# A change to a kernel

A Trainium2 kernel in Tile for eight cores. Each change is traced through the code before it is run; then its result is given, and at the end why.

## The inputs

From the reference program:

~~~python
D_MODEL = 2048
BATCH = 1
SEQ = 256
DEPTH = 1
GDN_HEADS = 8
GDN_DK = D_MODEL // 16
GDN_DV = D_MODEL // GDN_HEADS
GDN_QK = GDN_HEADS * GDN_DK
GDN_V = GDN_HEADS * GDN_DV
CONV_WIDTH = 4
RET_HEADS = 8
RET_DK = D_MODEL // 16
RET_DV = D_MODEL // RET_HEADS
RET_QK = RET_HEADS * RET_DK
RET_V = RET_HEADS * RET_DV
ROPE_BASE = 10000.0
CHUNK = 64
D_FF = ((8 * D_MODEL // 3 + 255) // 256) * 256
EPS = 1e-6
IN_SPLITS = (2 * GDN_QK + GDN_V, GDN_V, GDN_HEADS, GDN_HEADS,
             RET_QK, RET_QK, RET_V, RET_V, D_MODEL, D_MODEL)
N_IN = sum(IN_SPLITS)
kernel_name = "hybrid_gdn_retention_gated_merge"
_drawn_inputs = setup_float32
def setup_float32(seed: int = 0) -> dict:
    key = jax.random.key(0)
    ks = jax.random.split(key, 16)
    f32 = jnp.float32
    x = jax.random.normal(ks[0], (BATCH, SEQ, D_MODEL), f32)
    norm1_w = 1.0 + 0.02 * jax.random.normal(ks[1], (DEPTH, D_MODEL), f32)
    w_in = jax.random.normal(ks[2], (DEPTH, D_MODEL, N_IN), f32) * D_MODEL ** -0.5
    conv_w = jax.random.normal(ks[3], (DEPTH, CONV_WIDTH, 2 * GDN_QK + GDN_V), f32) * CONV_WIDTH ** -0.5
    a_log = jnp.log(jax.random.uniform(ks[4], (DEPTH, GDN_HEADS), f32, 1.0, 16.0))
    dt = jnp.exp(jax.random.uniform(ks[5], (DEPTH, GDN_HEADS), f32, float(np.log(1e-3)), float(np.log(1e-1))))
    dt_bias = dt + jnp.log(-jnp.expm1(-dt))
    gdn_norm_w = 1.0 + 0.02 * jax.random.normal(ks[6], (DEPTH, GDN_DV), f32)
    ret_norm_w = 1.0 + 0.02 * jax.random.normal(ks[7], (DEPTH, RET_V), f32)
    w_out = jax.random.normal(ks[8], (DEPTH, D_MODEL, D_MODEL), f32) * D_MODEL ** -0.5
    norm2_w = 1.0 + 0.02 * jax.random.normal(ks[9], (DEPTH, D_MODEL), f32)
    w_gate = jax.random.normal(ks[10], (DEPTH, D_MODEL, D_FF), f32) * D_MODEL ** -0.5
    w_up = jax.random.normal(ks[11], (DEPTH, D_MODEL, D_FF), f32) * D_MODEL ** -0.5
    w_down = jax.random.normal(ks[12], (DEPTH, D_FF, D_MODEL), f32) * D_FF ** -0.5
    norm_f_w = 1.0 + 0.02 * jax.random.normal(ks[13], (D_MODEL,), f32)
    return {"x": x, "norm1_w": norm1_w, "w_in": w_in, "conv_w": conv_w, "a_log": a_log,
            "dt_bias": dt_bias, "gdn_norm_w": gdn_norm_w, "ret_norm_w": ret_norm_w,
            "w_out": w_out, "norm2_w": norm2_w, "w_gate": w_gate, "w_up": w_up,
            "w_down": w_down, "norm_f_w": norm_f_w}
def setup_float32(seed=0):
    import zlib
    import numpy as np
    out = dict(_drawn_inputs(seed))
    spreads = {}
    factors = {'norm1_w': 3.097,
     'gdn_norm_w': 26.863,
     'ret_norm_w': 26.787,
     'norm2_w': 12.971,
     'norm_f_w': 7.703}
    for name, (base, spread) in spreads.items():
        noise = np.random.default_rng([zlib.crc32(name.encode()), seed]).standard_normal(out[name].shape)
        drawn = base * np.exp(spread * noise) if base else spread * noise
        out[name] = __import__('jax').numpy.asarray(drawn.astype(out[name].dtype))
    for name, factor in factors.items():
        out[name] = (out[name] * factor).astype(out[name].dtype)
    return out
def setup_inputs():
    return {k: jnp.asarray(v).astype(jnp.bfloat16) for k, v in setup_float32(0).items()}
~~~

## The kernel

This version passes the check below. Parts that the changes do not touch are left out, as marked.

~~~python
import heapq
from collections import deque
from contextlib import ExitStack, nullcontext
import numpy as np
import ml_dtypes
import concourse.bass as bass
import concourse.tile as tile
from concourse import mybir
BF = mybir.dt.bfloat16
F32 = mybir.dt.float32
A = mybir.AluOpType
AF = mybir.ActivationFunctionType
PE = mybir.EngineType.PE
CORES = ("core_a", "core_b", "hbm")
EPS = 1e-6
FLIGHT = 4
D = 2048
FF = 704
def input_shard_spec():
    col = (None, None, CORES)
    return {
        "w_out": col,
        "w_gate": col,
        "w_up": col,
        "w_down": col,
        "ret_norm_w": (None, CORES),
        "norm2_w": (None, CORES),
        "norm_f_w": (CORES,),
    }
# ... lines 30 to 52 left out
class Pacer:
    def __init__(self):
        self.t = 0.0
        self.jobs = deque()
        self.due = []
        self.n = 0
    def at(self, delay, fn):
        self.n += 1
        heapq.heappush(self.due, (self.t + delay, self.n, fn))
    def _due(self):
        while self.due and self.due[0][0] <= self.t:
            heapq.heappop(self.due)[2]()
    def add(self, *jobs):
        self.jobs.extend(jobs)
    def step(self):
        self._due()
        while self.jobs:
            try:
                self.t += next(self.jobs[0])
                return True
            except StopIteration:
                self.jobs.popleft()
                self._due()
        return False
    def fill(self, ns):
        end = self.t + ns
        while self.t < end and self.step():
            pass
    def until(self, cond):
        while not cond():
            if not self.step():
                if cond() or not self.due:
                    break
                t, _, fn = heapq.heappop(self.due)
                self.t = max(self.t, t)
                fn()
def kernel(tc: tile.TileContext, ins: dict, outs: list) -> None:
# ... lines 90 to 98 left out
    V, S_, P_, T = nc.vector, nc.scalar, nc.gpsimd, nc.tensor
    pace = Pacer()
# ... lines 101 to 109 left out
    ):
        mixall = [kp.tile([128, 8, 256], BF, name=f"mixall{t}") for t in range(2)]
        hall = [kp.tile([128, 8, 256], BF, name=f"hall{t}") for t in range(2)]
        hss = [kp.tile([128, 8, 2], BF, name=f"hss{t}") for t in range(2)]
        wab = kp.tile([128, 8, 32], BF, name="wab")
# ... lines 115 to 117 left out
        ) as cc:
            def gather(idx, dst, src, cc=cc, ns=3000):
                inc = cc.remote_dma_broadcast_einops(
                    dst[:], src, remote_sem=cc.sems[idx], repeat="R p f -> S p R f"
                )
                cc.wait_inc(cc.sems[idx], inc, acquire=[dst[:]], expected_ns=ns)
            rows1 = wk.tile([16, 128], BF, name="rows1")
            ident_t = wk.tile([128, 128], BF, name="ident")
# ... lines 126 to 128 left out
            xt = [wp.tile([128, D], BF, name=f"x{t}", offset=110592 + 4096 * t) for t in range(2)]
            sp_last = [None]
            def spq(dst, src):
                with tc.issue_after(sp_last[0].ins) if sp_last[0] else nullcontext():
                    sp_last[0] = nc.sync.dma_start(dst, src)
                return sp_last[0]
            def load_x(hf):
                for t in range(2):
                    (S_.dma_start if t > hf else spq)(
                        xt[t][:, hf * 1024 : (hf + 1) * 1024],
                        x[0, t * 128 : (t + 1) * 128, hf * 1024 : (hf + 1) * 1024],
                    )
            load_x(0)
            stream = []
            def bulk(dst, src, flight=4):
                d = spq(dst, src)
                if len(stream) >= flight:
                    tc.add_manual_dep(
                        d.ins,
                        stream[-flight].ins.name,
                        mybir.DependencyInfo(
                            mybir.DependencyClass.Sync, mybir.DependencyReason.DATA
                        ),
                        reason="bulk in flight",
                    )
                stream.append(d)
                return d
            pid = nc.partition_id()
            wc = wp.tile([128, 16, 768], BF, name="wc", offset=0)
            wt = wp.tile([128, 16, 1280], BF, name="wt", offset=24576)
            def load_in(dst, c0, off, n, ks=(0, 8), step=8):
                for k0 in ks:
                    bulk(
                        dst[:, k0 : k0 + step, c0 : c0 + n],
                        w_in[0, k0 * 128 : (k0 + step) * 128, bass.ds(off + pid * n, n)].rearrange(
                            "(k p) c -> p k c", p=128
                        ),
                    )
            load_in(wc, 256, 2048, 256, (0, 4), 4)
            wab_own = wk.tile([128, 2, 16], BF, name="wab_own")
# ... lines 169 to 172 left out
            alog_b = wk.tile([128, 2], BF, name="alog_b")
# ... lines 174 to 178 left out
            rows2 = wk.tile([4, 512], BF, name="rows2")
# ... lines 180 to 182 left out
            small = wk.tile([128, 256], BF, name="small")
# ... lines 184 to 187 left out
            rotab = wk.tile([128, 769], BF, name="rotab")
# ... lines 189 to 194 left out
            gw = wk.tile([128, 256], BF, name="gw")
            rw = wk.tile([128, 256], BF, name="rw")
            rows3 = wk.tile([2, 128], BF, name="rows3")
# ... lines 198 to 203 left out
            wo = wk.tile([128, 16, 256], BF, name="wo")
            for k0 in (0, 8):
                bulk(
                    wo[:, k0 : k0 + 8, :],
                    ins["w_out"][0, k0 * 128 : (k0 + 8) * 128, :].rearrange("(k p) c -> p k c", p=128),
                )
            warm = wp.tile([128, 512], BF, name="warm", offset=118784)
            V.memset(warm[:], 0.0)
            warm_ps = pd.tile([128, 512], F32, name="dps")
            for _ in range(6):
                T.matmul(warm_ps[:], warm[:, 0:128], warm[:], start=True, stop=True)
            cst = wk.tile([128, 4], F32, name="cst")
# ... lines 216 to 218 left out
            ones = wk.tile([128, 1], BF, name="ones")
# ... lines 220 to 222 left out
            def rsqrt(out_, in_, n):
                rk_i[0] = P_.tensor_tensor(out_, in_, cst[:, 0:n], A.pow)
            cols1 = wk.tile([128, 16], F32, name="cols1")
            uT = wp.tile([128, 16, 256], BF, name="uT", offset=118784)
            st = wk.tile([128, 12], F32, name="st")
            ms, rs1, hr1 = st[:, 4:6], st[:, 6:8], st[:, 8:10]
            def xhalf(hf, t):
                half = xt[t][:, hf * 1024 : (hf + 1) * 1024]
                sq = wp.tile([128, 1024], BF, name=f"sq{hf}{t}", offset=65536 + 2048 * (2 * hf + t))
                acc = st[:, 2 * hf + t : 2 * hf + t + 1]
                ts = slice(t * 128, (t + 1) * 128)
                nv = 8 if hf else 5
                tp = pm.tile([128, nv, 128], BF, name="pmt")
                ta = pd.tile([128, 8 - nv, 128], BF, name="dps") if nv < 8 else None
                if hf + t == 0:
                    rows_ps = pm.tile([128, 16], BF, name="pmt")
                    T.transpose(rows_ps[:], rows1[0:16, :], ident[0:16, 0:16])
                    V.tensor_copy(cols1[:], rows_ps[:])
                for kk in range(8):
                    o_ = tp[:, kk, :] if kk < nv else ta[:, kk - nv, :]
                    T.transpose(o_, half[:, kk * 128 : (kk + 1) * 128], ident)
                ev = V.tensor_tensor(
                    uT[:, hf * 8 : hf * 8 + nv, ts],
                    tp[:],
# ... lines 247 to 249 left out
                if hf == 0 and t:
                    with tc.issue_after(ev.ins):
                        V.tensor_tensor_reduce(sq[:], half, half, 1.0, 0.0, A.mult, A.add, acc)
                elif hf == 0:
# ... lines 254 to 262 left out
            def job_c(c0s, evacs):
                pss = [pd.tile([128, 256], F32, name="dps") for _ in c0s]
                for h4 in range(4):
                    for c0, ps in zip(c0s, pss):
                        for k in range(h4 * 4, h4 * 4 + 4):
                            T.matmul(
                                ps[:], wc[:, k, c0 : c0 + 128], uT[:, k, :], start=(k == 0), stop=(k == 15)
                            )
                            yield 131
                for ps, ev in zip(pss, evacs):
                    ev(ps)
            def job_t(t, c0, ev):
                ps = pd.tile([128, 256], F32, name="dps")
                for k in range(16):
                    T.matmul(
                        ps[:],
                        uT[:, k, t * 128 : (t + 1) * 128],
                        wt[:, k, c0 : c0 + 256],
                        start=(k == 0),
                        stop=(k == 15),
                    )
                    yield 131
                ev(ps)
            late = {}
            def ev_v(j):
                def f(ps):
                    late["v", j] = scaled(ps, last["ksT" if j else "kacc_i"])
                return f
            vjob = job_c([256, 384], [ev_v(0), ev_v(1)])
# ... lines 292 to 302 left out
            def pair_of(src, n, name):
                hl = wk.tile([128, 2 * n], BF, name=name)
                V.tensor_copy(hl[:, 0:n], src)
                last["pair"] = V.tensor_tensor(hl[:, n : 2 * n], src, hl[:, 0:n], A.subtract)
                return hl
            def spread(ps, hl, n, c, rhs):
                for i in range(2):
                    col = hl[:, i * n + c : i * n + c + 1]
                    T.matmul(ps, col.to_broadcast([128, 128]), rhs, start=(i == 0), stop=(i == 1))
            with tc.high_priority():
                rs1_hl = pair_of(rs1, 2, "rs1hl")
            xo = wk.tile([128, 2, 256], BF, name="xo")
            for t in range(2):
                P_.tensor_copy(xo[:, t, :], xt[t][:, bass.ds(pid * 256, 256)])
            rrow = wk.tile([128, 256], F32, name="rrow")
            cols = wk.tile([128, 16], F32, name="cols")
            ksT = wk.tile([128, 256], BF, name="ksT")
            qsT = wk.tile([128, 256], BF, name="qsT")
            vsT = wk.tile([128, 2, 256], BF, name="vsT")
            def scaled(ps, after=None):
                pp = rt.tile([128, 256], F32, name="pp", bufs=3)
                with tc.high_priority(), tc.issue_after(after.ins) if after else nullcontext():
                    V.tensor_tensor(pp[:], ps[:], rrow[:], A.mult)
                return pp
            def conv(pp, r0, after=None):
                acc = rt.tile([128, 256], F32, name="cacc", bufs=3)
                w3 = cols[:, r0 + 3 : r0 + 4]
                if r0 and not after:
                    S_.activation(acc[:], pp[:], AF.Copy, scale=w3)
                else:
                    with tc.issue_after(after.ins) if after else nullcontext():
                        V.tensor_scalar(acc[:], pp[:], w3, None, A.mult)
                for j in range(1, 4):
                    w = cols[:, r0 + 3 - j : r0 + 4 - j]
                    with tc.issue_after(last["ghl"].ins) if j == 2 and not r0 else nullcontext():
                        i = V.scalar_tensor_tensor(
                            acc[:, j:256], pp[:, 0 : 256 - j], w, acc[:, j:256], A.mult, A.add
# ... lines 340 to 343 left out
            def conv_silu(pp, r0, dst, after=None):
                acc = conv(pp, r0, after)
                with tc.issue_after(last["tab"].ins):
                    S_.activation(dst, acc[:], AF.Silu)
            def ev_k(ps):
                last["k_ps"] = ps
            def k_side(ps):
                rr_ps = pm.tile([128, 256], F32, name="pmt")
                for t in range(2):
                    spread(rr_ps[:, t * 128 : (t + 1) * 128], rs1_hl, 2, t, ident)
                with tc.high_priority():
                    last["rr"] = V.tensor_copy(rrow[:], rr_ps[:])
                    last["kpp"] = scaled(ps)
            def ev_q(ps):
                late["q"] = scaled(ps)
# ... lines 359 to 361 left out
            cv_ps = pm.tile([128, 16], BF, name="pmt")
# ... lines 363 to 366 left out
            ab_ps = pm.tile([128, 2, 16], F32, name="pmt")
            def ab_mm(t):
                for k in range(16):
                    T.matmul(
                        ab_ps[:, t, :],
                        uT[:, k, t * 128 : (t + 1) * 128],
                        wab[:, k // 2, (k % 2) * 16 : (k % 2 + 1) * 16],
                        start=(k == 0),
                        stop=(k == 15),
                    )
# ... lines 377 to 380 left out
            alog = wk.tile([128, 2], F32, name="alog")
            with tc.issue_after(last["sq"].ins):
                S_.copy(alog[:], alog_b[:])
            ab = wk.tile([128, 2, 2], F32, name="ab")
# ... lines 385 to 391 left out
            gs = wk.tile([128, 26], F32, name="gs")
# ... lines 393 to 412 left out
            th = wk.tile([128, 256], F32, name="th")
# ... lines 414 to 419 left out
            rot = [wk.tile([128, 256], BF, name=f"rot{s}") for s in range(2)]
            sc = wk.tile([128, 384], BF, name="sc")
            ready = set()
            pend = []
            def when(keys, fn):
                if all(k in ready for k in keys):
                    fn()
                else:
                    pend.append((keys, fn))
            at_t = {}
            def mark(key):
                ready.add(key)
                at_t[key] = pace.t
                for it in [p for p in pend if all(k in ready for k in p[0])]:
                    pend.remove(it)
                    it[1]()
            def ev_r(s):
                def f(ps):
                    raw = rt.tile([128, 256], BF, name="rraw", bufs=1)
                    hold = nullcontext() if s or "ZY" not in last else tc.issue_after(last["ZY"].ins)
                    with nullcontext() if s else tc.high_priority(), hold:
                        V.tensor_tensor(raw[:], ps[:], rrow[:], A.mult)
                    t1 = rt.tile([128, 256], BF, name="rt1", bufs=1)
                    P_.tensor_tensor(t1[:], raw[:], rotab[:, 0:256], A.mult)
                    t2 = rt.tile([128, 256], BF, name="rt2", bufs=2)
                    if s:
# ... lines 446 to 449 left out
                        V.tensor_tensor(rot[s][:], t1[:], t2[:], A.add)
                    else:
                        P_.tensor_tensor(t2[0:64, :], raw[64:128, :], rotab[64:128, 256:512], A.mult)
                        P_.tensor_tensor(t2[64:128, :], raw[0:64, :], rotab[0:64, 256:512], A.mult)
# ... lines 454 to 456 left out
                    if 0 in ready and 1 in ready:
                        pace.at(3900, scores)
                return f
            def scores():
                rq, rk_ = rot
                sc_ps = pm.tile([128, 384], F32, name="pmt")
                T.matmul(sc_ps[:, 0:256], rk_[:, 0:128], rq[:], start=True, stop=True)
                T.matmul(sc_ps[:, 256:384], rk_[:, 128:256], rq[:, 128:256], start=True, stop=True)
                V.tensor_tensor(sc[:, 0:256], sc_ps[:, 0:256], rotab[:, 512:768], A.mult)
                V.tensor_tensor(sc[:, 256:384], sc_ps[:, 256:384], rotab[:, 512:640], A.mult)
                ready.add("sc")
                for fn in waiting:
                    pace.at(2200, fn)
            waiting = []
            rv = [wk.tile([128, 256], BF, name=f"rv{t}") for t in range(2)]
            pb = [wk.tile([128, 256], BF, name=f"pb{t}") for t in range(2)]
            def ev_rv(t):
                def f(ps):
                    S_.activation(rv[t][:], ps[:], AF.Copy, scale=st[:, 6 + t : 7 + t])
                    if "sc" in ready:
                        pace.at(1500, lambda: ob(t))
                    elif t == 0:
                        waiting.append(lambda: ob(0))
                    else:
                        waiting.append(lambda: pace.at(5000, lambda: ob(1)))
                return f
            def ob(t):
                ob_ps = pm.tile([128, 256], F32, name="pmt")
                if t == 0:
                    T.matmul(ob_ps[:], sc[:, 0:128], rv[0][:], start=True, stop=True)
                else:
                    T.matmul(ob_ps[:], sc[:, 128:256], rv[0][:], start=True, stop=False)
                    T.matmul(ob_ps[:], sc[:, 256:384], rv[1][:], start=False, stop=True)
                with tc.high_priority() if t == 0 else nullcontext():
                    bst = rt.tile([128, 6], F32, name="bst")
                    V.bn_stats(bst[:], ob_ps[:])
                    mv = rt.tile([128, 4], F32, name="mv")
# ... lines 494 to 496 left out
                    obn = rt.tile([128, 256], BF, name="obn")
                    V.tensor_scalar(obn[:], ob_ps[:], mv[:, 0:1], mv[:, 3:4], A.subtract, A.mult)
                    V.scalar_tensor_tensor(pb[t][:], obn[:], 0.5, rw[:], A.mult, A.mult)
                mark(("pb", t))
            gt = [[wk.tile([128, 256], BF, name=f"gt{i}{t}") for i in range(4)] for t in range(2)]
            m1 = [wk.tile([128, 256], BF, name=f"m1{t}") for t in range(2)]
            def ev_g(t, i):
                def f(ps):
                    if i % 2 == 0:
                        S_.activation(gt[t][i][:], ps[:], AF.Silu, scale=st[:, 6 + t : 7 + t])
                    else:
                        S_.activation(gt[t][i][:], ps[:], AF.Tanh, scale=st[:, 8 + t : 9 + t])
                    if i == 1:
                        P_.tensor_tensor(m1[t][:], gt[t][0][:], gw[:], A.mult)
                        P_.tensor_tensor(gt[t][1][:], gt[t][1][:], m1[t][:], A.mult)
                        P_.tensor_tensor(m1[t][:], gt[t][1][:], m1[t][:], A.add)
                        mark(("m1", t))
                    if i == 3:
                        mx = rt.tile([128, 256], BF, name="mx")
                        def send():
                            mx_ps = pm.tile([128, 256], BF, name="pmt")
                            for j in range(2):
                                T.transpose(
                                    mx_ps[:, j * 128 : (j + 1) * 128], mx[:, j * 128 : (j + 1) * 128], ident
                                )
                            mxT = wk.tile([128, 256], BF, name=f"mxT{t}")
                            with tc.high_priority():
                                S_.copy(mxT[:], mx_ps[:])
                            gather(t, mixall[t], mxT[:])
                            pace.at((3400, 4400)[t], lambda: out_proj(t))
                        def mix():
                            with tc.high_priority():
                                V.scalar_tensor_tensor(
                                    gt[t][2][:], gt[t][3][:], 1.0, gt[t][2][:], A.add, A.mult
                                )
                                V.tensor_tensor(mx[:], gt[t][0][:], gt[t][2][:], A.add)
                            pace.at(max(at_t["ga", t] + 2300, at_t["pb", t] + 3100, pace.t + (1350, 1600)[t]) - pace.t, send)
                        when([("ga", t), ("sb", t)], mix)
                    if i == 2:
                        def gate_b():
                            with tc.high_priority() if t == 0 else nullcontext():
                                V.tensor_tensor(gt[t][2][:], gt[t][2][:], pb[t][:], A.mult)
                            mark(("sb", t))
                        when([("pb", t)], gate_b)
                return f
            h1 = [wk.tile([128, 2, 128], BF, name=f"h1_{t}") for t in range(2)]
            rs2 = [wk.tile([128, 128], F32, name=f"rs2_{t}") for t in range(2)]
            cols2 = wk.tile([128, 2], F32, name="cols2")
            xoT = wk.tile([128, 2, 256], BF, name="xoT")
            xc = wk.tile([128, 2, 256], F32, name="xc")
            def out_proj(t):
                ps = pd.tile([128, 2, 128], F32, name="dps")
# ... lines 549 to 558 left out
                hpay = wk.tile([128, 256], BF, name=f"hpay{t}")
                hsp = wk.tile([128, 2], BF, name=f"hsp{t}")
# ... lines 561 to 571 left out
                sq = rt.tile([128, 2, 128], BF, name="hsq")
                S_.activation(sq[:], h1[t][:], AF.Square)
                def send():
                    q_ps = pm.tile([128, 2], F32, name="pmt")
                    for j in range(2):
                        T.matmul(q_ps[:, j : j + 1], sq[:, j, :], ones[:], start=True, stop=True)
                    V.tensor_copy(hsp[:], q_ps[:])
                    gather(4 + t, hss[t], hsp[:])
                    ready.add(("hall", t))
                pace.at(1900, send)
            def rstd2(t):
                r2 = rt.tile([128, 4], F32, name="r2")
                V.reduce_sum(r2[:, 0:1], hss[t][:], axis=mybir.AxisListType.XY)
                V.tensor_scalar(r2[:, 1:2], r2[:, 0:1], 1.0 / D, EPS, A.mult, A.add)
                rsqrt(r2[:, 2:3], r2[:, 1:2], 1)
                hl = pair_of(r2[:, 2:3], 1, f"r2hl{t}")
                def f():
                    rp = pm.tile([128, 128], F32, name="pmt")
                    spread(rp[:], hl, 1, 0, ident)
                    V.tensor_copy(rs2[t][:], rp[:])
                return f
# ... lines 593 to 608 left out
            msl = wk.tile([128, 128], BF, name="msl")
            msl0 = wk.tile([128, 128], BF, name="msl0")
            muif = wk.tile([128, 128], BF, name="muif")
# ... lines 612 to 614 left out
            mk = {l: wk.tile([128, 256], BF, name=f"mk{l}") for l in (1, 2, 3)}
# ... lines 616 to 618 left out
            g_ps = pm.tile([128, 258], F32, name="pmt")
# ... lines 620 to 625 left out
            gsb = wk.tile([128, 3], F32, name="gsb")
            dd = wp.tile([128, 256], F32, name="dd", offset=110592)
            lexp = wp.tile([128, 256], BF, name="lexp", offset=110592 + 2048)
            eg, ek = gs[:, 8:10], gs[:, 10:11]
            egrow = wk.tile([128, 128], BF, name="egrow")
            lm = wk.tile([128, 2, 128], BF, name="lm")
            lm0 = wk.tile([128, 2, 128], BF, name="lm0")
            lmT = wk.tile([128, 2, 128], BF, name="lmT")
# ... lines 634 to 659 left out
            ss_ps = pm.tile([128, 2], F32, name="pmt")
            pace.fill(1500)
            kk_ps = pm.tile([128, 2, 128], F32, name="pmt")
# ... lines 663 to 665 left out
            with tc.high_priority():
                sqk = rt.tile([128, 256], BF, name="sqk")
# ... lines 668 to 673 left out
            attT = wk.tile([128, 2, 128], BF, name="attT")
            qgB = wk.tile([128, 128], BF, name="qgB")
            qe = wk.tile([128, 2], F32, name="qe")
            def lm_side():
                lt_ps = pm.tile([128, 2, 128], BF, name="pmt")
                for t in range(2):
                    T.transpose(lt_ps[:, t, :], lm[:, t, :], ident)
                V.tensor_tensor(lmT[:], lt_ps[:], ident.unsqueeze(1).to_broadcast([128, 2, 128]), A.add)
            def q_side():
                qk_ps = pm.tile([128, 2, 128], F32, name="pmt")
# ... lines 684 to 688 left out
                sqq = rt.tile([128, 256], BF, name="sqk")
                P_.tensor_tensor(sqq[:], qsT[:], qsT[:], A.mult)
                def norm():
                    qs_ps = pm.tile([128, 2], F32, name="pmt")
                    for t in range(2):
                        T.matmul(
                            qs_ps[:, t : t + 1], sqq[:, t * 128 : (t + 1) * 128], ones[:], start=True, stop=True
                        )
                    V.tensor_scalar(qe[:], qs_ps[:], EPS, 4.0 * 128.0 * EPS, A.add, A.mult)
                pace.at(2000, norm)
            kss, rk2, rk = gs[:, 12:14], gs[:, 14:16], gs[:, 16:18]
            nbr, br, cB = gs[:, 18:20], gs[:, 20:22], gs[:, 22:23]
            with tc.high_priority():
# ... lines 702 to 704 left out
                an = wk.tile([128, 2, 128], BF, name="an")
                P = wk.tile([128, 2, 128], BF, name="P")
# ... lines 707 to 722 left out
            wfb = wk.tile([128, 256], BF, name="wfb")
# ... lines 724 to 730 left out
            pace.fill(1500)
            pace.at(2500, lm_side)
            pt_ps = pm.tile([128, 2, 128], BF, name="pmt")
            for t in range(2):
                T.transpose(pt_ps[:, t, :], P[:, t, :], ident)
            PT = wk.tile([128, 2, 128], BF, name="PT")
# ... lines 737 to 739 left out
            ant = wk.tile([128, 2, 128], BF, name="ant")
            def ant_side():
                ant_ps = pm.tile([128, 2, 128], BF, name="pmt")
                for t in range(2):
                    T.transpose(ant_ps[:, t, :], an[:, t, :], ident)
                with tc.high_priority():
                    S_.copy(ant[:], ant_ps[:])
                for l in range(1, 4):
                    level(l, False)
                    level(l, True)
                cl[4] = an
            pace.at(1750, ant_side)
            def level(l, tr):
                c = wp.tile(
                    [128, 2, 128],
                    BF,
                    name=f"cl{int(tr)}{l}",
                    offset=(116224 if tr else 113664) + 512 * l,
                )
                P_.tensor_tensor(
                    c[:],
                    mk[l][:, 128 * tr : 128 * tr + 128].unsqueeze(1).to_broadcast([128, 2, 128]),
                    (ant if tr else an)[:],
                    A.mult,
                )
                (clt if tr else cl)[l] = c
            identb = ident.unsqueeze(1).to_broadcast([128, 2, 128])
            def mm2(ps, o, lhs, rhs):
                for t in range(2):
                    T.matmul(ps[:, o + t, :], lhs[:, t, :], rhs[:, t, :], start=True, stop=True)
                pace.t += 130
            def pair():
                return (
                    pg.tile([128, 4, 128], F32, name="gX"),
                    pg.tile([128, 4, 128], F32, name="gY"),
                )
            kSc = wk.tile([128, 128], BF, name="kSc")
            bv = [wk.tile([128, 256], BF, name=f"bv{t}") for t in range(2)]
            def v_side(t):
                v_ps = pm.tile([128, 256], BF, name="pmt")
                for j in range(2):
                    T.transpose(
                        v_ps[:, j * 128 : (j + 1) * 128], vsT[:, j, t * 128 : (t + 1) * 128], ident
                    )
                S_.activation(bv[t][:], v_ps[:], AF.Copy, scale=br[:, t : t + 1])
                if t:
                    return
                kt_ps = pm.tile([128, 128], BF, name="pmt")
                T.transpose(kt_ps[:], ksT[:, 0:128], ident)
                S_.activation(kSc[:], kt_ps[:], AF.Copy, scale=ek)
            def conv_q():
                conv_silu(late["q"], 4, qsT[:])
                pace.at(3500, q_side)
            def conv_v(j):
                conv_silu(late["v", j], 8 + 4 * j, vsT[:, j, :], None if j else last["an"])
                if j:
                    pace.at(3700, lambda: v_side(0))
                    pace.at(5200, lambda: v_side(1))
            convs = [lambda: conv_v(1), conv_q, lambda: None]
            pace.fill(500)
# ... lines 800 to 802 left out
            with tc.high_priority():
                P2 = wk.tile([128, 2, 128], BF, name="P2")
                P2T = wk.tile([128, 2, 128], BF, name="P2T")
                V.tensor_copy(P2[:], gx[:, 0:2, :])
                S_.copy(P2T[:], gy[:, 0:2, :])
                X = rt.tile([128, 2, 128], BF, name="X")
                Y = rt.tile([128, 2, 128], BF, name="Y")
# ... lines 810 to 818 left out
            with tc.high_priority():
                P4 = wk.tile([128, 2, 128], BF, name="P4")
                P4T = wk.tile([128, 2, 128], BF, name="P4T")
                X2 = rt.tile([128, 2, 128], BF, name="X")
                Y2 = rt.tile([128, 2, 128], BF, name="Y")
                S_.copy(P4[:], gx[:, 0:2, :])
                S_.copy(P4T[:], gy[:, 0:2, :])
                V.tensor_tensor(Y2[:], gy[:, 2:4, :], Y[:], A.add)
                V_x4 = V.tensor_tensor(X2[:], gx[:, 2:4, :], X[:], A.add)
                last["X4"] = V_x4
                X, Y = X2, Y2
            pace.fill(1300)
            with tc.high_priority():
                gx, gy = pair()
                mm2(gx, 0, P4T, X)
                mm2(gy, 0, P4, Y)
                X2 = rt.tile([128, 2, 128], BF, name="X")
                Y2 = rt.tile([128, 2, 128], BF, name="Y")
                V.tensor_tensor(Y2[:], gy[:, 0:2, :], Y[:], A.add)
                V.tensor_tensor(X2[:], gx[:, 0:2, :], X[:], A.add)
                X, Y = X2, Y2
            for l in range(1, 5):
                pace.fill(800)
                if l == 4:
                    break
                with tc.high_priority():
                    gx, gy = pair()
                    ZY = rt.tile([128, 2, 128], BF, name="ZY")
                    mm2(gy, 0, cl[l], Y)
                    last["ZY"] = V.tensor_copy(ZY[:], gy[:, 0:2, :])
                    ZX = rt.tile([128, 2, 128], BF, name="ZX")
                    mm2(gx, 0, clt[l], X)
                    S_.copy(ZX[:], gx[:, 0:2, :])
                pace.fill(800)
                with tc.high_priority():
                    gx, gy = pair()
                    mm2(gy, 0, X, ZY)
                    Y2 = rt.tile([128, 2, 128], BF, name="Y")
                    V.tensor_tensor(Y2[:], gy[:, 0:2, :], Y[:], A.add)
                    mm2(gx, 0, Y, ZX)
                    X2 = rt.tile([128, 2, 128], BF, name="X")
                    V.tensor_tensor(X2[:], gx[:, 0:2, :], X[:], A.add)
                    X, Y = X2, Y2
                convs[l - 1]()
            with tc.high_priority():
                gx, gy = pair()
                ZY = rt.tile([64, 2, 64], BF, name="Z4", bufs=1)
                for t in range(2):
                    T.matmul(
                        gy[0:64, t, 0:64], cl[4][64:128, t, 0:64], Y[64:128, t, 64:128], start=True, stop=True
                    )
                V.tensor_copy(ZY[:], gy[0:64, 0:2, 0:64])
            pace.t += 65
            pace.fill(800)
            with tc.high_priority():
                gx, gy = pair()
                for t in range(2):
                    T.matmul(gy[0:64, t, 0:64], X[0:64, t, 0:64], ZY[:, t, :], start=True, stop=True)
                V.tensor_copy(Y[0:64, :, 64:128], gy[0:64, 0:2, 0:64])
            pace.t += 65
            pace.fill(1000)
            gx, gy = pair()
            o_pss = [g[:, 0:2, :].rearrange("p a b -> p (a b)") for g in (gx, gy)]
            u_ps = pm.tile([128, 256], F32, name="pmt")
            T.matmul(u_ps[:], Y[:, 0, :], bv[0][:], start=True, stop=True)
            uA = wk.tile([128, 256], BF, name="uA")
            with tc.high_priority():
                S_.copy(uA[:], u_ps[:])
            ra = wk.tile([128, 4], F32, name="ra")
            def oa_post(t, o_ps):
                junk = rt.tile([128, 256], BF, name="junk", bufs=1)
                S_.activation(junk[:], o_ps, AF.Square, scale=1.0 / 8, accum_out=ra[:, t : t + 1])
                with tc.high_priority():
                    V.tensor_tensor(ra[:, t : t + 1], ra[:, t : t + 1], qe[:, t : t + 1], A.add)
                    rsqrt(ra[:, 2 + t : 3 + t], ra[:, t : t + 1], 1)
                def gate():
                    with tc.high_priority(), tc.issue_after(last["rB"].ins):
                        V.scalar_tensor_tensor(
                            gt[t][0][:], o_ps, ra[:, 2 + t : 3 + t], m1[t][:], A.mult, A.mult
                        )
                    mark(("ga", t))
                when([("m1", t), ("rB", t)], gate)
            mark(("rB", 1))
            pace.fill(1200)
            T.matmul(o_pss[0], attT[:, 0, :], uA[:], start=True, stop=True)
            s_ps = pm.tile([128, 256], F32, name="pmt")
            T.matmul(s_ps[:], kSc[:], uA[:], start=True, stop=True)
            oa_post(0, o_pss[0])
            St = wk.tile([128, 256], BF, name="S")
            with tc.high_priority():
                S_.copy(St[:], s_ps[:])
            pace.fill(800)
            ks_ps = pm.tile([128, 256], F32, name="pmt")
            T.matmul(ks_ps[:], ksT[:, 128:256], St[:], start=True, stop=True)
            rB = wk.tile([128, 256], BF, name="rB")
            held = tc.issue_after(last["eps", 0].ins) if ("eps", 0) in last else nullcontext()
            with tc.high_priority(), held:
                last["rB"] = V.scalar_tensor_tensor(rB[:], ks_ps[:], cB, bv[1][:], A.mult, A.add)
            mark(("rB", 0))
            pace.fill(1000)
            ub_ps = pm.tile([128, 256], F32, name="pmt")
            T.matmul(ub_ps[:], Y[:, 1, :], rB[:], start=True, stop=True)
            uB = wk.tile([128, 256], BF, name="uB")
            with tc.high_priority():
                S_.copy(uB[:], ub_ps[:])
            pace.fill(800)
            T.matmul(o_pss[1], qgB[:], St[:], start=True, stop=False)
            T.matmul(o_pss[1], attT[:, 1, :], uB[:], start=False, stop=True)
            oa_post(1, o_pss[1])
            wgu = wp.tile([128, 16, 2, FF], BF, name="wgu", offset=65536)
            w5 = wp.tile([128, 16, 128], BF, name="w5", offset=110592)
            for lo, hi, step in ((0, 384, 2), (384, 704, 4)):
                for i, nm in enumerate(("w_gate", "w_up")):
                    for k0 in range(0, 16, step):
                        bulk(
                            wgu[:, k0 : k0 + step, i, lo:hi],
                            ins[nm][0, k0 * 128 : (k0 + step) * 128, lo:hi].rearrange(
                                "(k p) c -> p k c", p=128
                            ),
                        )
            wd = wp.tile([128, 8, 5, 256], BF, name="wd", offset=0)
            wdp = wp.tile([128, 4, 256], BF, name="wdp", offset=20480)
            def load_wd():
                wdv = ins["w_down"][0].rearrange("(r f) c -> r f c", r=8)
                for r in range(8):
                    bulk(wd[:, r, 0:3, :], wdv[r, 0:384, :].rearrange("(m p) c -> p m c", p=128), 4)
                    bulk(wd[:, r, 3:5, :], wdv[r, 448:704, :].rearrange("(m p) c -> p m c", p=128), 4)
                wdo = wdv[:, 384:448, :].rearrange("(j two) f c -> two f j c", two=2)
                for o in range(2):
                    bulk(wdp[64 * o : 64 * o + 64, :, :], wdo[o], 4)
                bulk(wfb[:], ins["norm_f_w"][:].rearrange("(o c) -> o c", o=1).to_broadcast([128, 256]), 4)
            def own_cols():
                xo_ps = pm.tile([128, 2, 256], BF, name="pmt")
                for t in range(2):
                    for j in range(2):
                        T.transpose(
                            xo_ps[:, j, t * 128 : (t + 1) * 128], xo[:, t, j * 128 : (j + 1) * 128], ident
                        )
                V.tensor_copy(xoT[:], xo_ps[:])
                c2_ps = pm.tile([128, 2], BF, name="pmt")
                T.transpose(c2_ps[:], rows3[:], ident[0:2, 0:2])
                V.tensor_copy(cols2[:], c2_ps[:])
                for j in range(2):
                    S_.activation(xc[:, j, :], xoT[:, j, :], AF.Copy, scale=cols2[:, j : j + 1])
            pace.at(2500, own_cols)
            pace.until(lambda: not pace.jobs)
            load_wd()
            apay = [wp.tile([128, 6, 128], BF, name=f"apay{t}", offset=118784 + 1536 * t) for t in range(2)]
            fpt = [wp.tile([128, 256], BF, name=f"fp{t}", offset=121856 + 512 * t) for t in range(2)]
            half = wk.tile([128, 1], F32, name="half")
            with tc.issue_after(last["eps", 0].ins):
                V.tensor_copy(half[:], rotab[:, 768:769])
            def job_pair(t, m0, m1):
                jobs = [job_gu(t, m0), job_gu(t, m1)]
                for _ in range(2):
                    for j in jobs:
                        for _ in range(16):
                            yield next(j)
                for j in jobs:
                    for c in j:
                        yield c
            def job_gu(t, m):
                n = 2 if m < 5 else 1
                ps = pd.tile([128, n, 128], F32, name="dps")
                for s in range(n):
                    for k in range(16):
                        c0 = (0, 128, 256, 448, 576)[m] if m < 5 else 0
                        T.matmul(
                            ps[:, s, :],
                            wgu[:, k, s, c0 : c0 + 128] if m < 5 else w5[:, k, :],
                            hall[t][:, k // 2, (k % 2) * 128 : (k % 2 + 1) * 128],
                            start=(k == 0),
                            stop=(k == 15),
                        )
                        yield 66
                def ev():
                    rsb = rs2[t][:].unsqueeze(1).to_broadcast([128, n, 128])
                    gu = rt.tile([128, n, 128], BF, name=f"gu{n}")
                    V.tensor_tensor(gu[:], ps[:], rsb, A.mult)
                    sg = rt.tile([128, 128], BF, name="sg")
                    if n == 2:
                        last["sg"] = S_.activation(sg[:], gu[:, 0, :], AF.Silu)
                        gu_i = V.tensor_tensor(apay[t][:, m, :], sg[:], gu[:, 1, :], A.mult)
                        if (t, m) == (0, 2):
                            with tc.issue_after(gu_i.ins):
                                V.tensor_copy(
                                    w5[:].rearrange("p k (s c) -> p k s c", s=2), wgu[:, :, :, 384:448]
                                )
                    else:
                        u2 = rt.tile([128, 128], BF, name="u2", bufs=1)
                        V.tensor_copy(u2[0:64, :], gu[64:128, 0, :])
                        for o, up in ((64, gu[64:128, 0, :]), (0, u2[0:64, :])):
                            S_.activation(sg[o : o + 64, :], gu[0:64, 0, :], AF.Silu)
                            V.scalar_tensor_tensor(
                                apay[t][o : o + 64, 5, :],
                                sg[o : o + 64, :],
                                half[o : o + 64, :],
                                up,
                                A.mult,
                                A.mult,
                            )
                    mark(("gu", t, m))
                def ev0():
                    rs_mm[t]()
                    ev()
                if m == 0:
                    pace.at(1900, ev0)
                else:
                    ev()
                mark(("gu", t, m))
            rs_mm = {}
            if ("hall", 0) not in ready:
                pace.until(lambda: ("hall", 0) in ready)
            rs_mm[0] = rstd2(0)
            early = (0, 1, 2, 3)
            pace.add(*[job_gu(0, m) for m in early[:3]], job_pair(0, 3, 4))
            pace.until(lambda: ("hall", 1) in ready)
            rs_mm[1] = rstd2(1)
        aall = [wp.tile([128, 2, 8, 384], BF, name=f"aall{t}", offset=24576 + 12288 * t) for t in range(2)]
        fall = [wp.tile([128, 8, 256], BF, name=f"fall{t}", offset=49152 + 4096 * t) for t in range(2)]
        fsa = [wk.tile([128, 8, 2], F32, name=f"fsa{t}") for t in range(2)]
        with tc.collective(
            replica_groups=[list(range(8))], shared_outs=[s[:] for s in aall + fall + fsa], sems=10
        ) as cc2:
            def gather_a(i):
                t, h = divmod(i, 2)
                dst = aall[t][:, h]
                inc = cc2.remote_dma_broadcast_einops(
                    dst,
                    apay[t][:, 3 * h : 3 * h + 3, :].rearrange("p m t -> p (m t)"),
                    remote_sem=cc2.sems[i],
                    repeat="R p f -> S p R f",
                )
                cc2.wait_inc(cc2.sems[i], inc, acquire=[dst], expected_ns=4000)
            pace.add(job_gu(0, 5))
            pace.add(*[job_gu(1, m) for m in early])
            pace.add(job_gu(1, 5), job_gu(1, 4))
            when([("gu", 0, m) for m in (0, 1, 2)], lambda: gather_a(0))
            when([("gu", 1, m) for m in (0, 1, 2)], lambda: gather_a(2))
            when([("gu", 0, m) for m in (3, 4, 5)], lambda: gather_a(1))
            pace.until(lambda: not pace.jobs)
            gather_a(3)
            epsc = wk.tile([128, 1], F32, name="epsc")
            V.memset(epsc[:], EPS)
            with tc.issue_after(last["sg"].ins):
                S_.preload_act_table(AF.Sqrt)
            fss = [wk.tile([128, 2], F32, name=f"fs{t}") for t in range(2)]
            rf = [wk.tile([128, 3], F32, name=f"rf{t}") for t in range(2)]
            def gather_s(t):
                inc = cc2.remote_dma_broadcast_einops(
                    fsa[t][:], fss[t][:], remote_sem=cc2.sems[8 + t], repeat="R p f -> S p R f"
                )
                cc2.wait_inc(cc2.sems[8 + t], inc, acquire=[fsa[t][:]], expected_ns=2000)
            cut = (0, 192, 256)
            def gather_y(t, j):
                dst = fall[t][:, :, cut[j] : cut[j + 1]]
                inc = cc2.remote_dma_broadcast_einops(
                    dst,
                    fpt[t][:, cut[j] : cut[j + 1]],
                    remote_sem=cc2.sems[4 + 2 * t + j],
                    repeat="R p f -> S p R f",
                )
                cc2.wait_inc(cc2.sems[4 + 2 * t + j], inc, acquire=[dst], expected_ns=3000)
            def down(t):
                am = wp.tile([128, 4, 128], BF, name=f"am{t}", offset=123008 + 1024 * t)
                ao = aall[t][:, 1, :, 256:384].rearrange("p (j two) f -> p j two f", two=2)
                V.tensor_tensor(am[:], ao[:, :, 0, :], ao[:, :, 1, :], A.add)
                def half_y(j):
                    cs = slice(cut[j], cut[j + 1])
                    y = pd.tile([128, cut[j + 1] - cut[j]], F32, name="dps")
                    tiles = [(r, m) for m in range(3) for r in range(8)]
                    tiles += [(r, m) for m in (3, 4) for r in range(8)]
                    if t == 0:
                        tiles = [(r, m) for r in range(8) for m in range(5)]
                    for i, (r, m) in enumerate(tiles):
                        h, mm = divmod(m, 3)
                        T.matmul(
                            y[:],
                            aall[t][:, h, r, mm * 128 : (mm + 1) * 128],
                            wd[:, r, m, cs],
                            start=(i == 0),
                            stop=False,
                        )
                    for i in range(4):
                        T.matmul(y[:], am[:, i, :], wdp[:, i, cs], start=False, stop=False)
                    for b in range(2):
                        lo, hi = max(cut[j], 128 * b), min(cut[j + 1], 128 * b + 128)
                        if lo < hi:
                            T.matmul(
                                y[:, lo - cut[j] : hi - cut[j]],
                                h1[t][:, b, :],
                                ident[:, lo - 128 * b : hi - 128 * b],
                                start=False,
                                stop=hi == cut[j + 1],
                            )
                    js = rt.tile([128, 256], BF, name="junk", bufs=1)
                    S_.activation(js[:, 0 : cut[j + 1] - cut[j]], y[:], AF.Square, accum_out=fss[t][:, j : j + 1])
                    V.tensor_tensor(fpt[t][:, cs], y[:], wfb[:, cs], A.mult)
                    if j:
                        gather_s(t)
                    gather_y(t, j)
                return half_y
            def final(t):
                fs = rf[t]
                V.reduce_sum(fs[:, 0:1], fsa[t][:], axis=mybir.AxisListType.XY)
                S_.activation(fs[:, 1:2], fs[:, 0:1], AF.Sqrt, scale=1.0 / D, bias=epsc[:])
                V.reciprocal(fs[:, 2:3], fs[:, 1:2])
                fin = wp.tile([128, 8, 256], BF, name=f"fin{t}", offset=110592 + 4096 * t)
                ov = out[0, t * 128 : (t + 1) * 128, :].rearrange("p (r c) -> p r c", r=8)
                for q, lo, hi in ((nc.sync, 0, 2), (S_, 2, 4), (nc.sync, 4, 8)):
                    V.tensor_scalar(fin[:, lo:hi, :], fall[t][:, lo:hi, :], fs[:, 2:3], None, A.mult)
                    q.dma_start(ov[:, lo:hi, :], fin[:, lo:hi, :])
            with tc.manual_schedule(
                engines={mybir.EngineType.DVE, mybir.EngineType.Activation, mybir.EngineType.Pool}
            ):
                d0 = down(0)
                d0(0)
                d0(1)
                d1 = down(1)
                final(0)
                d1(0)
                d1(1)
                final(1)
~~~

## The check

Each version is built for the chip and then run in the instruction-level simulator with its race detector on. The run must end, and the outputs must be finite and agree with the reference within bounds. A version can fail by a data race, a semaphore race, a deadlock, NaN or inf, wrong values, a read of memory that it has not written, or a refusal by the build. The simulator fills memory that was never written with NaN and refuses most reads of bytes that still belong to an earlier tile. Tile gives a tile its slot at its first write; tiles of one tag take their slots in the order in which the code first writes them, while other ready work may be reordered; a deadlock over slots is found when the kernel is built.

## Change 1, to the kernel above

~~~diff
--- before.py
+++ after.py
@@ -941,11 +941,11 @@
             def load_wd():
                 wdv = ins["w_down"][0].rearrange("(r f) c -> r f c", r=8)
                 for r in range(8):
-                    bulk(wd[:, r, 0:3, :], wdv[r, 0:384, :].rearrange("(m p) c -> p m c", p=128), 4)
-                    bulk(wd[:, r, 3:5, :], wdv[r, 448:704, :].rearrange("(m p) c -> p m c", p=128), 4)
+                    bulk(wd[:, r, 0:3, :], wdv[r, 0:384, :].rearrange("(m p) c -> p m c", p=128), 10)
+                    bulk(wd[:, r, 3:5, :], wdv[r, 448:704, :].rearrange("(m p) c -> p m c", p=128), 10)
                 wdo = wdv[:, 384:448, :].rearrange("(j two) f c -> two f j c", two=2)
                 for o in range(2):
-                    bulk(wdp[64 * o : 64 * o + 64, :, :], wdo[o], 4)
+                    bulk(wdp[64 * o : 64 * o + 64, :, :], wdo[o], 10)
                 bulk(wfb[:], ins["norm_f_w"][:].rearrange("(o c) -> o c", o=1).to_broadcast([128, 256]), 4)
             def own_cols():
                 xo_ps = pm.tile([128, 2, 256], BF, name="pmt")
@@ -1031,7 +1031,7 @@
                 pace.until(lambda: ("hall", 0) in ready)
             rs_mm[0] = rstd2(0)
             early = (0, 1, 2, 3)
-            pace.add(*[job_gu(0, m) for m in early[:3]], job_pair(0, 3, 4))
+            pace.add(job_pair(0, 0, 1), job_gu(0, 2), job_pair(0, 3, 4))
             pace.until(lambda: ("hall", 1) in ready)
             rs_mm[1] = rstd2(1)
         aall = [wp.tile([128, 2, 8, 384], BF, name=f"aall{t}", offset=24576 + 12288 * t) for t in range(2)]
~~~

### Trace

1. The diff, hunk by hunk.
 - Hunk 1a: in `load_wd` the 16 `bulk` calls into `wd` take flight 10 instead of 4.
 - Hunk 1b: the two `bulk` calls into `wdp` take 10; the `wfb` call stays at 4.
 - Hunk 2: `job_gu(0,0), job_gu(0,1), job_gu(0,2)` become `job_pair(0, 0, 1), job_gu(0, 2)`. Touched: tag `dps`, `hall[0]`, `wgu`, `rs2[0]`, `apay[0]`, and the order of `ev`, `ev0` and `mark`.

2. Hunk 1a: does the list index hold? `bulk` does `if len(stream) >= flight` and then uses `stream[-flight]`. The wgu loop alone adds 2·8 + 2·4 = 24 entries, so `stream[-10]` exists. The first wd load then depends on the tenth entry back, a wgu load. The middle one (r=4, first half, the ninth wd load) still looks at a wgu load, and the last wd load (the sixteenth) looks at the sixth. The edge only limits how many are in flight.

3. Do more wd loads in flight hit live bytes? `wd` is 8·5·256·2 = 20480 bytes at offset 0, and `wdp` is 4·256·2 = 2048 at 20480, ending at 22528. Both lie inside the old `wc` (16·768·2 = 24576). The readers of `wc` are the `job_c` matmuls; Tile's tracking makes the overlapping write wait for those reads, and that dependency does not come from `stream`. The wgu bytes start at 65536, so no two loads in flight share bytes.

4. Could ten loads confuse a semaphore? The Trainium skill's DMA page warns that two DMAs in flight on one semaphore can satisfy a wait early. Here the waits are generated by Tile, which writes all semaphores; no hand-written count depends on 4. Hunk 1b has the same form, with disjoint partition halves `64 * o`. Closed.

5. Hunk 2, matmul side. In `job_pair` the first round takes 16 steps of `job_gu(0,0)` (s=0, k=0..15), then 16 of `job_gu(0,1)`; the second round does s=1 for each. Two `dps` tiles are open. Each s group has `start=(k == 0)` and `stop=(k == 15)` and ends before the next opens in the same tile, and two live PSUM tiles do not share a bank. The later `job_pair(0, 3, 4)` needs the same two slots. First writes come in order m=0, m=1. No clash of accumulation groups.

6. Hunk 2, evacuation. After both rounds each generator has yielded 32 times and stands at its last yield. The tail is `for j in jobs: for c in j: yield c`. Resuming m=0 ends its loops and reaches `if m == 0: pace.at(1900, ev0)`; `ev0` is put on the heap for `t + 1900`. `mark(("gu", 0, 0))` follows, and the generator ends without a yield. The `for` goes at once to m=1, which also ends its loops and takes `else: ev()`. No `pace.step` runs between, since all this sits inside one `next(self.jobs[0])`.

7. What does `ev()` for m=1 need? Its first lines: `rsb = rs2[t][:]...` and `V.tensor_tensor(gu[:], ps[:], rsb, A.mult)`. Who writes `rs2[0]`? `V.tensor_copy(rs2[t][:], rp[:])` inside `f`, the function that `rstd2(0)` returns and `rs_mm[0]` holds. Printed code calls it only in `ev0`: `rs_mm[t]()`. The call `rs_mm[0] = rstd2(0)` emits the reduce, the rsqrt and `pair_of`, but not `f`.

8. Could `ev0` have come first? Before the change, `job_gu(0,0)` queued `ev0` and `job_gu(0,1)` then advanced the clock 32·66 = 2112, over 1900, so `_due` ran `ev0` before m=1 reached `ev`. Now the clock advances 0 between the two. `_due` runs only at the top of `step` or after StopIteration, both later than this `ev()`. The order is fixed in Python, not by the scheduler.

9. Does Tile repair it? Dependencies follow traced order, so the later `tensor_copy` into `rs2[0]` becomes a write after this read. The multiply for m=1 reads a tile with no earlier write, hence no slot given by a write and no data. out_proj is partly left out, but the value comes only from `rstd2`, called after `hall` 0 is ready.

10. The remaining places: `job_gu(0,2)` takes 2112 steps of clock, so its `ev` follows `ev0`. The three `gu` marks are all set before `gather_a(0)` is registered, and the t=1 jobs keep the old order.

11. Weighing: the flight change closes. The read of `rs2[0]` ahead of its only printed write occurs on every schedule and should show as a read of memory never written; NaN spreading onward is the second reading.

Verdict before the run: it reads memory that it has not written, or goes out of bounds (chance of passing: 3 in 100).

### Result

The version read memory that it had not written, or went out of bounds.

~~~text
concourse.bass_interp.WorkerFailure: Worker process crashed during simulation: 1 (exit code 1), 2 (exit code 1), 3 (exit code 1), 4 (exit code 1), 5 (exit code 1), 6 (exit code 1), 7 (exit code 1), 8 (exit code 1)
Worker 1 raised RuntimeError: Attempt to read data for sbuf tensor rs2_0_417 (id: 71) accessed memory that's uninitialized
(The other workers' errors are in this exception's `raised`, and on stderr.)
~~~

## Trying a fix

Steps 6 to 9 of the trace found this fault: in `job_pair(0, 0, 1)` the `ev` of m=1 is traced before `ev0`. The message's `rs2_0_417` is the tile named `rs2_0`, read before `rs_mm[0]` has written it; ids 417 and 71 are only labels.

~~~diff
--- before.py
+++ after.py
@@ -1022,5 +1022,5 @@
                     rs_mm[t]()
                     ev()
-                if m == 0:
+                if (t, m) == (1, 0):
                     pace.at(1900, ev0)
                 else:
@@ -1031,4 +1031,5 @@
                 pace.until(lambda: ("hall", 0) in ready)
             rs_mm[0] = rstd2(0)
+            pace.at(1900, rs_mm[0])
             early = (0, 1, 2, 3)
             pace.add(job_pair(0, 0, 1), job_gu(0, 2), job_pair(0, 3, 4))
~~~

`rs_mm[0]` now falls due 1900 after `rstd2(0)`, while the pair needs 64·66 = 4224 steps of clock before its first `ev`, so `rs2[0]` is written first. For t=1 the 2112 of m=1 still exceeds 1900. The risk is `dps` and `pmt` slots, whose counts are left out: `out_proj(1)` may open a third `dps` beside the pair. Writing `rs2[0]` early leaves that wait no likely cycle. Chance of passing: 87 in 100.

The patched version passed the check.

The run confirms that `rs2[0]` is now written before both evacuations; the patched version was not run on a chip. The patch cures the fault and keeps the pair and the flight of 10. It gives up the deferral of m=0's `ev` for t=0. The order rests on clock counts; `job_gu(1, 0)` still relies on 2112 exceeding 1900, where a condition would be firmer. The slot risk rested on left-out lines, and the build of the patched version found no deadlock over slots.

## Why change 1 failed

The deciding rule is Tile's: it orders accesses as they are traced, so a write traced after a read waits for that read and cannot feed it.

Before the change, `job_gu(0, 1)` ran as a job of its own after `job_gu(0, 0)`, and its 32 yields carried the clock past the delay on `ev0`.

A chip would be harmed too (not run): `gu` for m=1 would be scaled by leftover SBUF bytes and carried through `apay[0]` to the output.

The trace in hindsight. The forecast before the first run was right. Steps 6 to 8 decided it and hold, as do the 24 wgu entries and the 20480 and 2048 bytes of steps 2 and 3.

Step 5's "needs the same two slots" is a guess, since the buffer count of `pd` is not printed. Step 10's claim that the marks are set "before `gather_a(0)` is registered" is not shown either: `pace.until(lambda: ("hall", 1) in ready)` may stop before those jobs finish; `when` serves either order.

The passing run of the patched version keeps both flight hunks and `job_pair(0, 0, 1)`, so it bears out that they do no harm together once `rs2[0]` is written in time. No run tested the flight hunks alone.

To carry over. When job generators are interleaved and one defers a callback by a clock delay, check that the clock still advances past the delay before any other job's evacuation reads what that callback writes.
